# A change to a kernel

A Trainium2 kernel in raw Bass for eight cores. Each change is traced through the code before it is run; then its result is given, and at the end why.

## The inputs

From the reference program:

~~~python
D_MODEL = 1024
BATCH = 1
SEQ = 1024
DEPTH = 1
CTX_LEN = 256
GRID_W = 64
POOL_WIDTH = D_MODEL
POOL_GROUPS = 4
POOL_GROUP_DIM = POOL_WIDTH // POOL_GROUPS
POOL_WINDOWS = (2, 4, 8, 16)
N_HEADS = 16
QK_NOPE = 128
QK_ROPE = 64
V_DIM = 128
Q_LORA = 256
KV_LORA = 128
MLA_WIDTH = N_HEADS * V_DIM
ROPE_THETA = 10000.0
Q_BLOCK = 128
NORM_EPS = 1e-6
IN_SPLITS = (POOL_WIDTH, POOL_WIDTH, Q_LORA, KV_LORA + QK_ROPE, MLA_WIDTH, D_MODEL, D_MODEL)
IN_WIDTH = sum(IN_SPLITS)
kernel_name = "hybrid_pool_mla_prefix_dit_block"
_drawn_inputs = setup_inputs
def setup_inputs(seed: int = 0) -> dict:
    key = jax.random.key(seed)
    ks = jax.random.split(key, 20)
    f32 = jnp.float32
    n = lambda k, shape, s: jax.random.normal(k, shape, f32) * s
    return {
        "x": n(ks[0], (BATCH, SEQ, D_MODEL), 1.0),
        "c": n(ks[1], (BATCH, D_MODEL), 1.0),
        "ctx": n(ks[2], (BATCH, CTX_LEN, D_MODEL), 1.0),
        "c_ctx": n(ks[3], (D_MODEL,), 1.0),
        "ada_w": n(ks[4], (DEPTH, D_MODEL, 3 * D_MODEL), D_MODEL ** -0.5),
        "ada_b": n(ks[5], (DEPTH, 3 * D_MODEL), 0.02),
        "norm_g": 1.0 + n(ks[6], (DEPTH, D_MODEL), 0.05),
        "w_in": n(ks[7], (DEPTH, D_MODEL, IN_WIDTH), D_MODEL ** -0.5),
        "b_gate": n(ks[8], (DEPTH, 2 * D_MODEL), 0.02),
        "w_pool": n(ks[9], (DEPTH, POOL_GROUPS, POOL_GROUP_DIM, POOL_GROUP_DIM), POOL_GROUP_DIM ** -0.5),
        "pool_scale": 1.0 + n(ks[10], (DEPTH, POOL_WIDTH), 0.1),
        "q_norm_g": 1.0 + n(ks[11], (DEPTH, Q_LORA), 0.05),
        "w_qb": n(ks[12], (DEPTH, Q_LORA, N_HEADS * (QK_NOPE + QK_ROPE)), Q_LORA ** -0.5),
        "kv_norm_g": 1.0 + n(ks[13], (DEPTH, KV_LORA), 0.05),
        "w_kvb": n(ks[14], (DEPTH, KV_LORA, N_HEADS * (QK_NOPE + V_DIM)), KV_LORA ** -0.5),
        "w_proj_pool": n(ks[15], (DEPTH, POOL_WIDTH, D_MODEL), POOL_WIDTH ** -0.5),
        "w_proj_mla": n(ks[16], (DEPTH, MLA_WIDTH, D_MODEL), MLA_WIDTH ** -0.5),
        "w_out": n(ks[17], (DEPTH, D_MODEL, D_MODEL), D_MODEL ** -0.5),
        "final_g": 1.0 + n(ks[18], (D_MODEL,), 0.05),
    }
def setup_inputs(seed=0):
    import zlib
    import numpy as np
    out = dict(_drawn_inputs(seed))
    spreads = {}
    factors = {'ctx': 8.0,
     'ada_b': 4.093,
     'norm_g': 2.679,
     'b_gate': 8.0,
     'q_norm_g': 8.0,
     'kv_norm_g': 8.0}
    for name, (base, spread) in spreads.items():
        noise = np.random.default_rng([zlib.crc32(name.encode()), seed]).standard_normal(out[name].shape)
        drawn = base * np.exp(spread * noise) if base else spread * noise
        out[name] = __import__('jax').numpy.asarray(drawn.astype(out[name].dtype))
    for name, factor in factors.items():
        out[name] = (out[name] * factor).astype(out[name].dtype)
    return out
~~~

## The kernel

This version passes the check below. Parts that the changes do not touch are left out, as marked.

~~~python
from contextlib import ExitStack
import numpy as np
import concourse.bass as bass
from concourse import mybir
F32 = mybir.dt.float32
F32R = mybir.dt.float32r
BF16 = mybir.dt.bfloat16
ACT = mybir.ActivationFunctionType
ALU = mybir.AluOpType
AX_X = mybir.AxisListType.X
CORES = 8
P = 128
D = 1024
KT = D // P
SEQ = 1024
CTX = 256
XT = SEQ // P
CT = CTX // P
NKT = XT + CT
KEYS = NKT * P
BANK = 512
HEADS = 16
# ... lines 23 to 26 left out
ROPE = 64
RH = ROPE // 2
# ... lines 29 to 31 left out
KVL = 128
KVW = KVL + ROPE
# ... lines 34 to 42 left out
SCALE = float(NOPE + ROPE) ** -0.5
O_U, O_GP, O_QA = 0, D, 2 * D
O_KV = O_QA + QL
O_GM = O_KV + KVW
# ... lines 47 to 65 left out
RAW_KINDS = ("scale", "shift", "x", "qn", "qr", "kb", "mix", "gate")
# ... lines 67 to 69 left out
FIRST_PIECES = [("scale", 0), ("scale", 1), ("scale", 2), ("scale", 3), ("x", 0), ("shift", 0), ("x", 1), ("shift", 1),
                ("x", 2), ("shift", 2), ("x", 3), ("shift", 3), ("x", 4), ("qa", 0), ("u", 0), ("qn", 0),
                ("qn", 1), ("qr", 0), ("u", 1), ("kb", 0), ("u", 2), ("u", 3)]
# ... lines 73 to 81 left out
AT = {p: i for i, p in enumerate(PIECES)}
SPLIT = [p for p in PIECES if p[0] not in RAW_KINDS]
SPLIT_AT = {p: j for j, p in enumerate(SPLIT)}
# ... lines 85 to 87 left out
HALF_AT = {p: n for n, p in enumerate(HALVES)}
def unit_pieces(unit):
    kind, n = unit
    return [(kind, n * UNIT_PIECES[kind] + j) for j in range(UNIT_PIECES[kind])]
def step_pieces(h):
    units = STEP_UNITS[h] if h < HEADS else TAIL_UNITS if h == HEADS else []
    pieces = [p for u in units for p in unit_pieces(u) if p in SPLIT_AT]
    if HALVED in units:
        del pieces[0]
    if h + 1 < HEADS and HALVED in STEP_UNITS[h + 1]:
        pieces.append(unit_pieces(HALVED)[0])
# ... lines 99 to 105 stand in the diff
LO_COUNT = {}
for _p in SPLIT:
    LO_COUNT[_p] = 1 + sum(1 for q in SPLIT[:SPLIT_AT[_p]] if lo_on_pool(q) == lo_on_pool(_p))
def out_pair(h):
    return (h - 3) // 2 if h >= 3 and h % 2 else None
def turn_group(h):
    return (h - 7) // 4 if h >= 7 and h % 4 == 3 else None
def w_uses():
    uses = [("kv", t) for t in range(NKT - 1)] + [("qa", 0), ("kv", NKT - 1)]
    uses += [("qnT", 0), ("u", 0), ("u", 1), ("qr", 0), ("qr", 1), ("u", 2), ("u", 3)]
    for h in range(HEADS):
# ... lines 117 to 134 left out
W_USES = w_uses()
W_AT = {u: n for n, u in enumerate(W_USES)}
W_BANK = [(n + (n > W_AT["o", PAIRS - 1]) + (n > W_AT["pm", 6])) % 2 for n in range(len(W_USES))]
def used_before(use):
    n = W_AT[use]
    return max((i for i in range(n) if W_BANK[i] == W_BANK[n]), default=None)
T_USES = [("x", n) for n in range(2 * NKT)] + [("win", n) for n in range(4)]
T_USES += [("qn", n) for n in range(HEADS // 4)] + [("q2", n) for n in range(HEADS // 4)]
T_AT = {u: n for n, u in enumerate(T_USES)}
T_PT = len(T_USES)
T_ELSEWHERE = [T_AT["win", n] for n in (2, 3)]
# ... lines 146 to 152 stand in the diff
END_PARTS = ((0, BANK), (BANK, BANK + BANK // 2), (BANK + BANK // 2, D))
S_CHUNKS = ((0, 512), (512, 1024), (1024, KEYS))
ROWS = [("mix", 0), ("mix", 1), ("mp", 0), ("mp", 1), ("mm", 0), ("mm", 1)]
ROW_AT = {r: n for n, r in enumerate(ROWS)}
TANH = [u for u in W_USES if u[0] in ("gm", "gp", "mp", "mm")]
TANH_AT = {u: n for n, u in enumerate(TANH)}
TURNED = [u for u in W_USES if u[0] in ("zT", "zpT", "yT")]
TURNED_AT = {u: n for n, u in enumerate(TURNED)}
TURNED_KINDS = ("zT", "zpT", "yT")
class Chip:
    pass
class Settled:
    def __init__(self, engine, sem):
        self.engine, self.sem, self.n = engine, sem, 0
# ... lines 167 to 174 left out
def build_program(nc, k):
    with ExitStack() as ctx:
        def sb(name, shape, dt=F32, place=ctx):
            return place.enter_context(nc.sbuf_tensor(name, shape, dt))
        def sem(name):
            return ctx.enter_context(nc.semaphore(name))
# ... lines 181 to 204 left out
        kcs = sb("kcs", [P, 2, XT, RH])
        with ExitStack() as place:
# ... lines 207 to 209 left out
        with ExitStack() as place:
# ... lines 211 to 213 left out
        with ExitStack() as place:
            ada_row = sb("ada_row", [P, D], place=place)
        with ExitStack() as place:
            hT = sb("hT", [P, KT, P], place=place)
        row = sb("row", [P, 2, BANK])
        with ExitStack() as place:
            wc = sb("wc", [P, KT, 2, KVW], F32R, place)
            xTH = sb("xTH", [P, XB, BANK], F32R, place)
            xTL = sb("xTL", [P, XB, BANK], F32R, place)
            cond32 = sb("cond32", [P, KT, QUAD], place=place)
        with ExitStack() as place:
            lsq = sb("lsq", [P, NKT, KVL], place=place)
        cTH = sb("cTH", [P, KEYS], F32R)
        cTL = sb("cTL", [P, KEYS], F32R)
        k2H = sb("k2H", [P, KEYS], F32R)
        k2L = sb("k2L", [P, KEYS], F32R)
        ctokH = sb("ctokH", [P, NKT, KVL], F32R)
        ctokL = sb("ctokL", [P, NKT, KVL], F32R)
        with ExitStack() as place:
# ... lines 233 to 239 stand in the diff
        with ExitStack() as place:
            xr = sb("xr", [P, D], place=place)
            xh = sb("xh", [P, D], place=place)
        hTH = sb("hTH", [P, KT, P], F32R)
        hTL = sb("hTL", [P, KT, P], F32R)
        with ExitStack() as early:
# ... lines 246 to 255 stand in the diff
            gtH = sb("gtH", [P, 2, KT, P], F32R, early)
            gtL = sb("gtL", [P, 2, KT, P], F32R, early)
            th_c = sb("th_c", [P, KT, 2], place=early)
            xrH = sb("xrH", [P, D], F32R, early)
# ... lines 260 to 268 stand in the diff
                qn = sb("qn", [P, QL], place=place)
                kvrow = sb("kvrow", [P, KVW], place=place)
            rtmp = sb("rtmp", [P, 4, XT, RH], place=early)
        E = sb("E", [P, KEYS])
        sg = sb("sg", [P, 2, GROUP_COLS])
        th = sb("th", [P, BANK])
        with ExitStack() as place:
            ptH = sb("ptH", [P, NKT, 2 * P], F32R, place)
            ptL = sb("ptL", [P, NKT, 2 * P], F32R, place)
        with ExitStack() as place:
            xo = sb("xo", [P, D], place=place)
# ... lines 280 to 289 left out
        with ExitStack() as place:
            dT = sb("dT", [P, KT, P], place=place)
        with ExitStack() as place:
# ... lines 293 to 300 left out
        psT = [ctx.enter_context(nc.psum_tensor(f"psT{b}", [P, BANK], F32)) for b in range(2)]
# ... lines 302 to 342 left out
        t_ps = sem("t_ps")
        t_hi = sem("t_hi")
        t_free = sem("t_free")
# ... lines 346 to 348 left out
        w_ps = sem("w_ps")
        w_free = sem("w_free")
        hT_ps = sem("hT_ps")
        hT_rdy = sem("hT_rdy")
        hTH_rdy = sem("hTH_rdy")
        hTL_rdy = sem("hTL_rdy")
        gtH_rdy = sem("gtH_rdy")
        kvb_ps = sem("kvb_ps")
        kvrow_rdy = sem("kvrow_rdy")
        kv_rdy = sem("kv_rdy")
        lsq_rdy = sem("lsq_rdy")
        lss_rdy = sem("lss_rdy")
        lrms_rdy = sem("lrms_rdy")
        cn_rdy = sem("cn_rdy")
# ... lines 363 to 377 stand in the diff
        pv_ps = sem("pv_ps")
        olat_rdy = sem("olat_rdy")
        th_rdy = sem("th_rdy")
        zp_rdy = sem("zp_rdy")
        mp_rdy = sem("mp_rdy")
        turnedH = sem("turnedH")
        base_rdy = sem("base_rdy")
        y_rdy = sem("y_rdy")
        gate_used = sem("gate_used")
        r_ps = sem("r_ps")
# ... lines 388 to 403 left out
        def wait_used(eng, p):
# ... lines 405 to 407 left out
            elif kind == "qn":
                eng.wait_ge(t_ps, T_AT["qn", 2 * j + 1] + 1)
            elif kind == "kb":
                eng.wait_ge(l_ps, L_END)
# ... lines 412 to 415 left out
            else:
                last = {"qr": 1, "mix": 1}.get(kind, j if kind in ("u", "qa", "pm") else j // 2)
# ... lines 418 to 438 left out
        def s_bank(b):
            return psS[:, b * BANK:(b + 1) * BANK]
        def end_bank(i):
            c0, c1 = END_PARTS[i]
            return s_bank(i)[:, 0:c1 - c0]
        def turned_rows(m):
            place = (psO[:], psW[0][:], psW[1][:], s_bank(2))[m] if m < 4 else psO[:]
            return place[:, 0:2 * QKT]
        def window_bank(n):
            if n in (2, 3):
                return s_bank(n % 2)
            return (psW if n in (4, 5) else psT)[n % 2][:]
        def window_sums(n, kt):
            return window_bank(n)[:, kt % 2 * 2 * P:(kt % 2 + 1) * 2 * P].rearrange("p (g n) -> p g n", g=2)
        def low_part(engine, p, parts=1):
            engine.wait_ge(hi_rdy, SPLIT_AT[p] + 1)
            step = PW // parts
            for c in range(0, PW, step):
# ... lines 457 to 464 stand in the diff
                i = AT[p]
                if i >= NR:
                    kind, j = old = PIECES[i - NR]
                    if kind == "x":
                        sp.wait_ge(t_ps, 4 * (j + 1))
                        sp.wait_ge(ssq_rdy, 2 * (j + 1) + (2 * j > HALO_AT))
                        if j == 0:
                            sp.wait_ge(xr_rdy, 1)
                    elif kind == "gate":
                        sp.wait_ge(gate_used, 2 * (j + 1))
# ... lines 475 to 478 left out
            def row_of(r):
# ... lines 480 to 484 left out
                sp.dma_start(row[:, n % 2, :], k.rows[n:n + 1, :].to_broadcast([P, BANK])).then_inc(row_in[n % 2], 16)
            sp.dma_start(vt[:], k.vt).then_inc(vt_in, 16)
            for p in PIECES:
# ... lines 488 to 492 left out
                if p == ("qr", 0):
                    sp.dma_start(kcs[:], k.kcs).then_inc(tab_in, 16)
                    sp.dma_start(cinv[:], k.cinv).then_inc(tab_in, 16)
                if p == ("gm", 2):
                    sp.wait_ge(l_ps, L_END)
# ... lines 498 to 503 left out
                if p == ("gate", 3):
                    wait_used(sp, ("pp", 3))
                    sp.dma_start(gate[:], k.gate_b.to_broadcast([P, D])).then_inc(gate_in, 16)
# ... lines 507 to 509 left out
            sp.dma_start(fg[:], k.final_g.to_broadcast([P, D])).then_inc(end_in, 16)
            for c, half_rdy in enumerate((out0_rdy, out1_rdy)):
                sp.wait_ge(half_rdy, 1)
                cc = slice(c * BANK, (c + 1) * BANK)
# ... lines 514 to 516 left out
        def _(pool):
# ... lines 518 to 525 left out
            for j in range(4):
                q = slice(j * QKT, (j + 1) * QKT)
                nc.gpsimd.tensor_tensor(wg[:, q, :], wkv[:, q, :], gain[:, q, 1:2].to_broadcast([P, QKT, KVW]),
# ... lines 529 to 531 left out
                pool.wait_ge(wgH_rdy, 5 + j)
                nc.gpsimd.tensor_tensor(wc[:, q, 1, :], wg[:, q, :], wc[:, q, 0, :].bitcast(F32), ALU.subtract
                                        ).then_inc(wgL_rdy, 1)
            pool.wait_ge(xrH_rdy, 1)
            pool.dma_start(win[:], k.win).then_inc(win_in, 16)
            nc.gpsimd.tensor_tensor(xrL[:], xr[:], xrH[:].bitcast(F32), ALU.subtract).then_inc(xrL_rdy, 1)
            low(("qa", 0))
            low(("u", 0))
            low(("u", 1))
            pool.wait_ge(ctokH_rdy, 1)
            for t in range(0, NKT, 2):
# ... lines 543 to 552 stand in the diff
                    low(p)
        @block.scalar
        def _(act):
            settle = Settled(act, act_step)
            def copy(out, x, scale=1.0):
                return nc.scalar.activation(out, x, ACT.Copy, scale=scale)
            def high(p):
                j = SPLIT_AT[p]
                wait_raw(act, p)
                if j >= NH:
                    wait_used(act, SPLIT[j - NH])
                copy(hi(p), raw(p)).then_inc(hi_rdy, 1)
            def ada_rows(m):
# ... lines 566 to 569 left out
                copy(ada_row[:, j * GD:(j + 1) * GD], s_bank(j % 2 if m < 4 else 2)[:, 0:GD]).then_inc(rows_rdy, 1)
            def turned_x(n):
                act.wait_ge(t_ps, n + 1)
                if n >= XB:
                    act.wait_ge(w_ps, (n - XB) // 2 + 1)
                copy(xTH[:, n % XB, :], psT[n % 2][:]).then_inc(t_hi, 1)
            def windowed(pair):
                for n in range(4 * pair, 4 * pair + 4):
                    if pair:
                        act.wait_ge(win_ps, n - 3)
                    else:
                        act.wait_ge(t_ps, T_AT["win", n] + 1)
# ... lines 582 to 586 left out
            def latents_out(u):
                act.wait_ge(l_ps, u + 1)
                t0, t1 = LATENT_CHUNKS[u]
                copy(cTH[:, t0 * P:t1 * P], s_bank(u % 3)[:, 0:(t1 - t0) * P]).then_inc(l_act, 1)
# ... lines 591 to 597 left out
            for j in range(4):
# ... lines 599 to 604 left out
                q = slice(j * QKT, (j + 1) * QKT)
                copy(wx[:, q, 0, :], wg[:, q, :]).then_inc(wgH_rdy, 1)
# ... lines 607 to 620 left out
            def root(t0, n, done):
                act.wait_ge(ssq_rdy, done)
                rows = P if t0 < NKT else HALO_ROWS
                nc.scalar.activation(rms[0:rows, t0:t0 + n], ssq[0:rows, t0:t0 + n], ACT.Sqrt, scale=1.0 / D,
# ... lines 625 to 645 left out
            copy(hTH[:], hT[:]).then_inc(hTH_rdy, 1)
            high(("u", 0))
            act.wait_ge(kvb_ps, 1)
            copy(kvrow[0:2, :], psO[0:2, 0:KVW]).then_inc(kvrow_rdy, 1)
# ... lines 650 to 655 left out
            def query(n):
                act.wait_ge(t_ps, T_AT["qn", n] + 1)
                copy(qnope[:, 4 * n:4 * n + 4, :], psT[T_AT["qn", n] % 2][:].rearrange("p (a n) -> p a n", n=P)
                     ).then_inc(qn_free, 1)
            query(0)
            act.wait_ge(kv_rdy, 1)
            nc.scalar.activation(lsq[:], kv[:, :, 0:KVL], ACT.Square).then_inc(lsq_rdy, 1)
            query(1)
            act.wait_ge(lss_rdy, 1)
            nc.scalar.activation(lrms[:], lss[:], ACT.Sqrt, scale=1.0 / KVL, bias=eps[:, 0:1]).then_inc(lrms_rdy, 1)
            act.wait_ge(cn_rdy, 1)
            copy(ctokH[:], cn[:]).then_inc(ctokH_rdy, 1)
            query(2)
            query(3)
# ... lines 670 to 691 stand in the diff
                if h:
                    act.wait_ge(t_ps, T_PT + 3 * h)
                nc.scalar.activation(E[:], psS[:, 0:KEYS], ACT.Exp, bias=nmax[:, h:h + 1], accum_out=sums[:, h:h + 1]
                                     ).then_inc(e_rdy, 1)
            for p in step_pieces(0):
                high(p)
            exponent(0)
            def turned_weights(h, c):
                t0, t1 = PT_CHUNKS[c]
                n = 3 * h + c
                act.wait_ge(t_ps, T_PT + n + 1)
                if h >= 2 and h % 2 == 0 and c == 0:
                    act.wait_ge(pv_ps, h // 2)
                copy(ptH[:, t0:t1, (h % 2) * P:(h % 2 + 1) * P],
                     psT[(T_PT + n) % 2][:, 0:(t1 - t0) * P].rearrange("p (a n) -> p a n", n=P)).then_inc(t_hi, 1)
# ... lines 707 to 711 left out
            def turned(use):
                act.wait_ge(w_ps, W_AT[use] + 1)
                copy(turned_tiles(use)[0], bank(use)[:].rearrange("p (a n) -> p a n", n=P)).then_inc(turnedH, 1)
# ... lines 715 to 730 left out
            for h in range(HEADS):
# ... lines 732 to 736 left out
                nxt = step_pieces(h + 1)[:2]
# ... lines 738 to 770 left out
            for i, (c0, c1) in enumerate(END_PARTS):
# ... lines 772 to 781 left out
        def _(dve):
            settle = Settled(dve, dve_step)
            tt, stt, ts = nc.vector.tensor_tensor, nc.vector.scalar_tensor_tensor, nc.vector.tensor_scalar
            def sub_hi(out, x, h):
                return tt(out, x, h.bitcast(F32), ALU.subtract)
# ... lines 787 to 795 left out
            stt(out=cond[:].rearrange("p a j -> p j a"), in0=th_c[:].rearrange("p a j -> p j a"), scalar=1.0,
                in1=vt[:, V_C:V_C + 2 * KT].rearrange("p (j a) -> p j a", j=2), op0=ALU.add, op1=ALU.mult
# ... lines 798 to 801 left out
            nc.vector.tensor_reduce(pick[:], ident[:].rearrange("p (q r) -> p r q", q=QUADS)[:, 0:2, :], AX_X, ALU.add
                                    ).then_inc(pick_rdy, 1)
            def turned_x(n):
                dve.wait_ge(t_hi, n + 1)
                sub_hi(xTL[:, n % XB, :], psT[n % 2][:], xTH[:, n % XB, :]).then_inc(t_free, 1)
            def modulation(m):
                dve.wait_ge(ada_ps, m + 1)
                q = slice(m % 4 * QKT, (m % 4 + 1) * QKT)
# ... lines 810 to 812 left out
                step = stt(out=out, in0=parts, scalar=0.5,
                           in1=vt[:, bias:bias + QKT].unsqueeze(2).to_broadcast([P, QKT, 2]), op0=ALU.mult,
                           op1=ALU.add)
# ... lines 816 to 820 left out
                stt(out=gain[:, q, :], in0=out, scalar=1.0,
                    in1=vt[:, ng:ng + QKT].unsqueeze(2).to_broadcast([P, QKT, 2]), op0=ALU.add, op1=ALU.mult
                    ).then_inc(scale_rdy, 1)
                dve.wait_ge(scale_rdy, m + 1)
            def gained_weights(m):
                if m == 0:
                    dve.wait_ge(kv_in, 16)
                q = slice(m * QKT, (m + 1) * QKT)
                tt(wg[:, q, :], wkv[:, q, :], gain[:, q, 0:1].to_broadcast([P, QKT, KVW]), ALU.mult
                   ).then_inc(wg_rdy, 1)
            def gained_low(m):
                q = slice(m * QKT, (m + 1) * QKT)
                dve.wait_ge(wgH_rdy, m + 1)
                sub_hi(wx[:, q, 1, :], wg[:, q, :], wx[:, q, 0, :]).then_inc(wgL_rdy, 1)
# ... lines 835 to 841 left out
            def latents_of(t):
                dve.wait_ge(w_ps, W_AT["kv", t] + 1)
                ps = bank(("kv", t))
                settle(ts(kv[:, t, :], ps[:, 0:KVW], rstd[:, t:t + 1], None, ALU.mult))
                stt(out=kv[:, t, :], in0=ps[:, KVW:2 * KVW], scalar=rstd[:, t:t + 1], in1=kv[:, t, :], op0=ALU.mult,
                    op1=ALU.add).then_inc(w_free, 1)
            def windowed(pair):
                for n in range(4 * pair, 4 * pair + 4):
                    dve.wait_ge(gtH_rdy, 2 * n + 2)
                    for kt in (n % 4 * 2, n % 4 * 2 + 1):
                        last = stt(out=gtL[:, :, kt, :], in0=window_sums(n, kt), scalar=gain[:, kt, 0:1],
                                   in1=gtH[:, :, kt, :].bitcast(F32), op0=ALU.mult, op1=ALU.subtract)
                    last.then_inc(win_free if pair else t_free, 1)
            def own_tokens(j):
                dve.wait_ge(shift_rdy, j + 1)
                for kt in range(j * QKT, (j + 1) * QKT):
                    last = ts(hT[:, kt, :], psS[:, kt * P:(kt + 1) * P], gain[:, kt, 0:1], mod_shift[:, kt, 0:1],
                              ALU.mult, ALU.add)
                if j == 3:
                    last.then_inc(hT_rdy, 1)
            def inverse_rms(t0, n):
                rows = P if t0 < NKT else HALO_ROWS
                settle(nc.vector.reciprocal(rstd[0:rows, t0:t0 + n], rms[0:rows, t0:t0 + n]))
# ... lines 865 to 872 left out
            for t in range(2, NKT):
# ... lines 874 to 886 left out
                if t == HALO_AT + 1:
                    rows = slice(0, HALO_ROWS)
# ... lines 889 to 892 left out
                    r = slice(LO_ROWS, HALO_ROWS)
                    sub_hi(xhH[r, :], xh[r, :], xhH[r, :]).then_inc(xhL_rdy, 1)
# ... lines 895 to 897 left out
            sub_hi(hTL[:], hT[:], hTH[:]).then_inc(hTL_rdy, 1)
# ... lines 899 to 905 left out
            settle(nc.vector.tensor_copy(kvb[:].rearrange("p a n -> p (a n)"), s_bank(2)[:, 0:2 * KVW]))
# ... lines 907 to 912 left out
            dve.wait_ge(w_free, W_AT["kv", NKT - 1] + 1)
            tt(kv[:, 0:XT, :], kv[:, 0:XT, :], kvb[:, 0:1, :].to_broadcast([P, XT, KVW]), ALU.add)
            tt(kv[:, XT:, :], kv[:, XT:, :], kvb[:, 1:2, :].to_broadcast([P, CT, KVW]), ALU.add).then_inc(kv_rdy, 1)
# ... lines 916 to 919 left out
            dve.wait_ge(lsq_rdy, 1)
            nc.vector.tensor_reduce(lss[:], lsq[:], AX_X, ALU.add).then_inc(lss_rdy, 1)
            dve.wait_ge(kv_rdy, 1)
            dve.wait_ge(lrms_rdy, 1)
            settle(nc.vector.reciprocal(lrstd[:], lrms[:]))
            tt(cn[:], kv[:, :, 0:KVL], lrstd[:].unsqueeze(2).to_broadcast([P, NKT, KVL]), ALU.mult).then_inc(cn_rdy, 1)
            dve.wait_ge(tab_in, 32)
            branch_in(0)
            first, second = kv[:, 0:XT, KVL:KVL + RH], kv[:, 0:XT, KVL + RH:KVW]
            tt(rtmp[:, 0], first, kcs[:, 0], ALU.mult)
# ... lines 930 to 947 stand in the diff
                    dve.wait_ge(qr_rdy, 1)
                ps = bank(("qr", c))[:].rearrange("p (h b r) -> p h b r", b=2, r=RH)
                cos, sin = (kcs[:, i, 0:1, :].to_broadcast([P, 8, RH]) for i in range(2))
                tt(rtmp[:, 0], ps[:, :, 0], cos, ALU.mult)
                tt(rtmp[:, 1], ps[:, :, 1], sin, ALU.mult)
                tt(rtmp[:, 2], ps[:, :, 1], cos, ALU.mult)
# ... lines 954 to 962 stand in the diff
                dve.wait_ge(l_act, L_Q + n + 1)
                stt(out=qtL[:, 4 * n:4 * n + 4, :], in0=s_bank((L_Q + n) % 3).rearrange("p (a n) -> p a n", a=4),
# ... lines 965 to 977 stand in the diff
            query_rotary(1)
            query_low(3)
            query_rotary(2)
            query_rotary(3)
            windowed(1)
            low(("u", 3))
            def maximum(h):
                dve.wait_ge(s_ps, h + 1)
                nc.vector.tensor_reduce(nmax[:, h:h + 1], psS[:, 0:KEYS], AX_X, ALU.max, negate=True
                                        ).then_inc(nmax_rdy, 1)
# ... lines 988 to 990 left out
            for p in step_pieces(0):
                low(p)
            def turned_weights(h, c):
                t0, t1 = PT_CHUNKS[c]
                n = 3 * h + c
                dve.wait_ge(t_hi, 2 * NKT + n + 1)
                cols = slice((h % 2) * P, (h % 2 + 1) * P)
                sub_hi(ptL[:, t0:t1, cols], psT[(T_PT + n) % 2][:, 0:(t1 - t0) * P].rearrange(
                    "p (a n) -> p a n", n=P), ptH[:, t0:t1, cols]).then_inc(t_free, 1)
# ... lines 1000 to 1003 left out
            def evacuate(use):
                kind, n = use
                ps = bank(use)
                cc = slice(n % 2 * BANK, (n % 2 + 1) * BANK)
                if kind not in TURNED_KINDS:
                    dve.wait_ge(w_ps, W_AT[use] + 1)
                if kind == "o":
                    dve.wait_ge(e_rdy, 2 * n + 2)
                    settle(nc.vector.reciprocal(rinv[:, 2 * n:2 * n + 2], sums[:, 2 * n:2 * n + 2]))
                    for j in range(2):
                        h = 2 * n + j
                        s = slice(h % HG * P, (h % HG + 1) * P)
# ... lines 1016 to 1018 left out
                elif kind in TURNED_KINDS:
                    dve.wait_ge(turnedH, TURNED_AT[use] + 1)
                    H, L = turned_tiles(use)
                    sub_hi(L, ps[:].rearrange("p (a n) -> p a n", n=P), H).then_inc(w_free, 1)
# ... lines 1023 to 1025 left out
                elif kind == "mix":
                    r = wait_row(use)
                    tt(pooled[:, cc], ps[:], r, ALU.mult).then_inc(w_free, 1)
                elif kind == "gm":
                    dve.wait_ge(th_rdy, TANH_AT[use] + 1)
                    stt(out=sg[:, n % 2, :], in0=th[:], scalar=1.0, in1=ps[:], op0=ALU.add, op1=ALU.mult
                        ).then_inc(w_free, 1)
                elif kind == "gp":
                    dve.wait_ge(th_rdy, TANH_AT[use] + 1)
                    stt(out=th[:], in0=th[:], scalar=1.0, in1=ps[:], op0=ALU.add, op1=ALU.mult).then_inc(w_free, 1)
# ... lines 1036 to 1040 left out
                elif kind in ("mp", "mm"):
                    r = wait_row(use)
                    wait_th(dve, TANH_AT[use])
                    tt(th[:], ps[:], r, ALU.add).then_inc(w_free, 1)
                elif kind == "pm":
                    if n < 2:
                        nc.vector.tensor_copy(ymla[:, cc], ps[:]).then_inc(w_free, 1)
                    else:
                        tt(ymla[:, cc], ymla[:, cc], ps[:], ALU.add).then_inc(w_free, 1)
                elif kind == "gate":
                    if n == 0:
                        dve.wait_ge(gate_in, 16)
                    stt(out=gate[:, cc], in0=ps[:], scalar=0.5, in1=gate[:, cc], op0=ALU.mult, op1=ALU.add
                        ).then_inc(w_free, 1)
            def gate_sum(j):
                wait_raw(dve, ("gate", j))
                for a in range(2):
# ... lines 1058 to 1063 left out
                    stt(out=gacc[:], in0=w, scalar=c, in1=gacc[:], op0=ALU.mult, op1=ALU.add).then_inc(gate_used, 1)
            def gated_pool(c):
                dve.wait_ge(th_rdy, TANH_AT["mp", c] + 1)
                cc = slice(c * BANK, (c + 1) * BANK)
                stt(out=ypool[:, cc], in0=th[:], scalar=1.0, in1=ypool[:, cc], op0=ALU.add, op1=ALU.mult
                    ).then_inc(mp_rdy, 1)
            for h in range(HEADS):
# ... lines 1071 to 1087 left out
                for p in step_pieces(1)[:2] + step_pieces(2)[:2] if h == 1 else step_pieces(h + 1)[:2] if h else []:
# ... lines 1089 to 1094 left out
            def merged_base(c):
                cc = slice(c * BANK, (c + 1) * BANK)
                dve.wait_ge(th_rdy, TANH_AT["mm", c] + 1)
                settle(stt(out=ymla[:, cc], in0=mmt[:, cc], scalar=1.0, in1=ymla[:, cc], op0=ALU.add, op1=ALU.mult))
                tt(ypool[:, cc], ypool[:, cc], ymla[:, cc], ALU.add).then_inc(base_rdy, 1)
            def merged(c):
                cc, use = slice(c * BANK, (c + 1) * BANK), ("pm", 6 + c)
                dve.wait_ge(base_rdy, c + 1)
                dve.wait_ge(w_ps, W_AT[use] + 1)
                stt(out=ymla[:, cc], in0=mmt[:, cc], scalar=1.0, in1=bank(use)[:], op0=ALU.add, op1=ALU.mult
                    ).then_inc(w_free, 1)
                dve.wait_ge(w_free, W_AT[use] + 1)
                tt(ymla[:, cc], ymla[:, cc], ypool[:, cc], ALU.add).then_inc(y_rdy, 1)
# ... lines 1108 to 1120 left out
            for i, (c0, c1) in enumerate(END_PARTS):
                cc = slice(c0, c1)
                dve.wait_ge(r_ps, i + 1)
                settle(stt(out=res[:, cc], in0=end_bank(i), scalar=0.5, in1=gate[:, cc], op0=ALU.mult, op1=ALU.mult))
                tt(res[:, cc], res[:, cc], xo[:, cc], ALU.add).then_inc(res_rdy, 1)
                dve.wait_ge(res_rdy, i + 1)
                settle(tt(resg[:, cc], res[:, cc], fg[:, cc], ALU.mult))
            dve.wait_ge(fss_rdy, len(END_PARTS))
            nc.vector.tensor_reduce(frms[:, 0:1], fsq[:], AX_X, ALU.add).then_inc(frms_rdy, 1)
# ... lines 1130 to 1134 left out
        def _(pe):
            mm = nc.tensor.matmul
            def turn(out, x):
                return nc.tensor.transpose(out, x, ident[:])
            def w_bank(use):
                n = used_before(use)
                if n is not None:
                    pe.wait_ge(w_free, n + 1)
                return bank(use)
            def t_bank(n):
                if n >= 2:
                    old = n - 4 if n - 2 in T_ELSEWHERE else n - 2
                    if old < T_PT and T_USES[old][0] == "qn":
                        pe.wait_ge(qn_free, T_USES[old][1] + 1)
                    else:
                        pe.wait_ge(t_free, t_freed(old))
                return psT[n % 2]
# ... lines 1152 to 1158 stand in the diff
                if m == 0:
                    pe.wait_ge(pick_rdy, 1)
                if m > 4:
                    pe.wait_ge(shift_rdy, m - 4)
                for i in range(QKT):
                    o = m % 4 * QKT + i
                    last = mm(turned_rows(m)[:, 2 * i:2 * (i + 1)], ada_row[:, o * P:(o + 1) * P], pick[:], start=True,
                              stop=True)
                last.then_inc(ada_ps, 1)
            def ada(m):
                p = ("scale" if m < 4 else "shift", m % 4)
# ... lines 1170 to 1174 left out
                ps = s_bank(m % 2 if m < 4 else 2)
                for kt in range(KT):
                    q = slice(kt % QUADS * QUAD, (kt % QUADS + 1) * QUAD)
# ... lines 1178 to 1182 left out
            def warm(n):
                for _ in range(n):
                    mm(psT[1][:, 0:P], ones[:].to_broadcast([P, P]), ones[:].to_broadcast([P, P]), start=True,
# ... lines 1186 to 1191 left out
            def latents_of(t):
                if t:
                    pe.wait_ge(wgL_rdy, 4 if t < XT else 8)
                pe.wait_ge(t_free, 2 * t + 2)
                w = wx if t < XT else wc
                ps = w_bank(("kv", t))
                for kt in range(KT):
                    if t == 0 and kt % QKT == 0:
                        pe.wait_ge(wgL_rdy, kt // QKT + 1)
                    b, f = (2 * t + kt // 4) % XB, slice(kt % 4 * P, (kt % 4 + 1) * P)
                    mm(ps[:, 0:2 * KVW], xTH[:, b, f], w[:, kt].rearrange("p a n -> p (a n)"), start=(kt == 0),
                       stop=False)
                    last = mm(ps[:, 0:KVW], xTL[:, b, f], w[:, kt, 0, :], start=False, stop=(kt == KT - 1))
                last.then_inc(w_ps, 1)
            def turn_tokens(t):
                wait_raw(pe, ("x", t // 2))
                for half in range(2):
                    ps = t_bank(2 * t + half)
                    for f in range(4):
                        kt = 4 * half + f
                        last = turn(ps[:, f * P:(f + 1) * P], x_tile(t)[:, kt * P:(kt + 1) * P])
                    last.then_inc(t_ps, 1)
# ... lines 1214 to 1217 left out
            for t in range(2, NKT):
# ... lines 1219 to 1223 left out
                if t == 3:
                    pe.wait_ge(xr_rdy, 1)
                    for kt in range(KT):
                        last = turn(psS[:, kt * P:(kt + 1) * P], xr[:, kt * P:(kt + 1) * P])
# ... lines 1228 to 1230 left out
            def windowed(n):
                pair = n // 4
                if n in (0, 1):
                    t_bank(T_AT["win", n])
                if n == 4:
                    pe.wait_ge(w_free, W_AT["qr", 1] + 1)
                if n in (6, 7):
                    pe.wait_ge(t_free, t_freed(T_AT["q2", n - 4]))
                ps = window_bank(n)
                for i in range(2):
                    kt = n % 4 * 2 + i
                    c, q = slice(kt * P, (kt + 1) * P), slice(2 * pair * P, 2 * (pair + 1) * P)
# ... lines 1243 to 1246 left out
                last.then_inc(win_ps if pair else t_ps, 1)
            def branch_in(g):
                p = ("u", g)
                wait_lo(pe, p)
                if g < 2:
                    pe.wait_ge(t_free, T_AT["win", 3] + 1)
# ... lines 1253 to 1255 left out
                for kt in range(KT):
                    w = slice(kt * GD, (kt + 1) * GD)
# ... lines 1258 to 1261 left out
            for kt in range(KT):
                last = mm(psO[0:2, 0:KVW], mod_shift[:, kt, :], wkv[:, kt, :], start=(kt == 0), stop=(kt == KT - 1))
# ... lines 1264 to 1268 left out
            for kt in range(KT):
                w = slice(kt * QL, (kt + 1) * QL)
# ... lines 1271 to 1274 left out
            for j in range(2):
                last = mm(s_bank(2)[:, j * KVW:(j + 1) * KVW], ident[0:2, j:j + 1].to_broadcast([2, P]),
# ... lines 1277 to 1281 left out
            for i in range(QLT):
                last = turn(ps[:, i * P:(i + 1) * P], qn[:, i * P:(i + 1) * P])
# ... lines 1284 to 1290 left out
            def turn_latents():
                pe.wait_ge(cn_rdy, 1)
                for u in range(L_KR):
                    ps = l_bank(u)
                    t0, t1 = LATENT_CHUNKS[u]
                    for t in range(t0, t1):
                        last = turn(ps[:, (t - t0) * P:(t - t0 + 1) * P], cn[:, t, :])
                    last.then_inc(l_ps, 1)
            pe.wait_ge(w_free, W_AT["qnT", 0] + 1)
            for n in range(HEADS // 4):
                p = ("qn", n // 2)
                wait_raw(pe, p)
                ps = t_bank(T_AT["qn", n])
# ... lines 1304 to 1307 left out
                                  stop=(kt == QLT - 1))
                last.then_inc(t_ps, 1)
                if n == 3:
                    turn_latents()
                if n % 2:
                    branch_in(n // 2)
            p = ("qr", 0)
            wait_raw(pe, p)
            for c in range(2):
                ps = w_bank(("qr", c))
                for kt in range(QLT):
# ... lines 1319 to 1333 stand in the diff
            for n in range(HEADS // 4):
                ps = l_bank(L_Q + n)
                pe.wait_ge(qn_free, n + 1)
                for i in range(4):
                    h = 4 * n + i
# ... lines 1339 to 1350 stand in the diff
                    windowed(n + 4)
            def scores(h):
                if h:
# ... lines 1354 to 1360 stand in the diff
                    mm(out, qtH[:, h, :], cTH[:, c], start=True, stop=False)
                    mm(out, qtH[:, h, :], cTL[:, c], start=False, stop=False)
                    mm(out, qtL[:, h, :], cTH[:, c], start=False, stop=False)
                    mm(out, q2T[:, h, :], k2H[:, c], start=False, stop=False)
                    last = mm(out, q2T[:, h, :], k2L[:, c], start=False, stop=True)
                last.then_inc(s_ps, 1)
            scores(0)
            branch_in(2)
            branch_in(3)
            def turn_weights(h, chunks):
                pe.wait_ge(e_rdy, h + 1)
                for c in chunks:
                    t0, t1 = PT_CHUNKS[c]
                    ps = t_bank(T_PT + 3 * h + c)
                    for t in range(t0, t1):
                        last = turn(ps[:, (t - t0) * P:(t - t0 + 1) * P], E[:, t * P:(t + 1) * P])
                    last.then_inc(t_ps, 1)
            def values(pair):
                pe.wait_ge(t_free, t_freed(T_PT + 6 * (pair + 1) - 1))
# ... lines 1380 to 1396 left out
            def turn_four(use, x, c0):
                ps = w_bank(use)
                for i in range(4):
                    last = turn(ps[:, i * P:(i + 1) * P], x[:, c0 + i * P:c0 + (i + 1) * P])
                last.then_inc(w_ps, 1)
            def project(use, H, L, tiles=range(KT)):
                kind, n = use
                ps = w_bank(use)
                for kt in tiles:
# ... lines 1406 to 1409 left out
                    w = slice(f * BANK, (f + 1) * BANK)
# ... lines 1411 to 1413 left out
            def project_group(use, heads=range(HG)):
# ... lines 1415 to 1418 left out
                for f in heads:
                    w = slice(f * BANK, (f + 1) * BANK)
# ... lines 1421 to 1423 left out
            def work(use):
# ... lines 1425 to 1439 left out
                elif kind == "mix":
# ... lines 1441 to 1444 left out
                    for g in (2 * n, 2 * n + 1):
                        for a in range(2):
                            w = slice((2 * g + a) * GD, (2 * g + a + 1) * GD)
# ... lines 1448 to 1450 left out
                elif kind == "gate":
# ... lines 1452 to 1454 left out
                    mm(ps[:], ones[:].to_broadcast([P, P]), gacc[:, n * BANK:(n + 1) * BANK], start=True,
# ... lines 1456 to 1490 left out
            for a in range(2):
                pe.wait_ge(w_free, W_AT["yT", a] + 1)
                for c in range(2):
                    p = ("wo", 2 * a + c)
                    wait_lo(pe, p)
                    for i, (c0, c1) in enumerate(END_PARTS):
                        if c0 // BANK != c:
                            continue
                        for f in range(4):
                            kt, w = 4 * a + f, slice(f * BANK + c0 - c * BANK, f * BANK + c1 - c * BANK)
# ... lines 1501 to 1509 left out
STREAM_AT = {p: n for n, p in enumerate(STREAMED)}
def rope_tables():
    half = ROPE // 2
    inv = (1.0 / (np.float32(10000.0) ** (np.arange(0, half, 2, dtype=np.float32) / np.float32(half)))
# ... lines 1514 to 1518 left out
def windows(core):
# ... lines 1520 to 1523 left out
    for g, w in enumerate(WINDOWS):
# ... lines 1525 to 1532 left out
def feature_tiles(w, t0, n, c0, width):
    part = w[t0 * P:(t0 + n) * P, c0:c0 + width]
    return part.reshape(n, P, width).transpose(1, 0, 2).reshape(P, n * width)
def kernel(x, c, ctx, c_ctx, ada_w, ada_b, norm_g, w_in, b_gate, w_pool, pool_scale, q_norm_g, w_qb,
# ... lines 1537 to 1544 left out
    quarter = ROPE // 4
    rot = np.concatenate([np.arange(quarter) + o * quarter for o in (0, 2, 1, 3)])
    heads_q = w_qb.reshape(QL, HEADS, NOPE + ROPE)
    q_nope = heads_q[:, :, :NOPE].reshape(QL, HEADS * NOPE)
    q_rope = heads_q[:, :, NOPE:][:, :, rot].reshape(QL, HEADS * ROPE)
    heads_kv = w_kvb.reshape(KVL, HEADS, NOPE + VD)
    w_kv = np.concatenate([w_in[:, O_KV:O_KV + KVL], w_in[:, O_KV + KVL:O_KV + KVW][:, rot]], axis=1)
    def piece(p):
# ... lines 1553 to 1563 left out
        if kind == "qr":
            return feature_tiles(q_rope, 0, QLT, 0, D)
        if kind == "kb":
            return heads_kv[:, :, :NOPE].transpose(2, 1, 0).reshape(NOPE, HEADS * KVL)
# ... lines 1568 to 1581 left out
    shared = {
        "stream": np.stack([piece(p) for p in STREAMED]),
        "vt": np.concatenate(vectors).reshape(V_END, P).T, "ident": np.eye(P, dtype=np.float32),
        "wkv": feature_tiles(w_kv, 0, KT, 0, KVW).reshape(P, KT, KVW),
# ... lines 1586 to 1590 left out
    for core in range(CORES):
        order = [(core + i) % XT for i in range(XT)]
# ... lines 1593 to 1614 left out
~~~

## The check

Each version is built for the chip and then run in the instruction-level simulator with its race detector on. The run must end, and the outputs must be finite and agree with the reference within bounds. A version can fail by a data race, a semaphore race, a deadlock, NaN or inf, wrong values, a read of memory that it has not written, or a refusal by the build. The simulator fills memory that was never written with NaN and refuses most reads of bytes that still belong to an earlier tile.

## Change 1, to the kernel above

~~~diff
--- before.py
+++ after.py
@@ -99,7 +99,7 @@
     return pieces
 POOL_LOW = {("qa", 0), ("u", 0), ("u", 1), ("u", 2)}
 for _h in range(HEADS):
-    POOL_LOW.update(step_pieces(_h)[0::2])
+    POOL_LOW.update(step_pieces(_h)[0 if _h else 1::2])
 POOL_LOW.update([("mm", 3), ("pm", 6), ("wo", 0), ("wo", 1)])
 def lo_on_pool(p):
     return p in POOL_LOW
@@ -146,7 +146,7 @@
 PT_CHUNKS = ((0, 4), (4, 8), (8, NKT))
 LATENT_CHUNKS = PT_CHUNKS
 L_KR = len(LATENT_CHUNKS)
-L_Q = L_KR + NKT // 2
+L_Q = L_KR + len(LATENT_CHUNKS)
 L_END = L_Q + HEADS // 4
 SHIFT_AT = (2, 4, 6, 8)
 HALO_AT = 7
@@ -233,7 +233,7 @@
             wkv = sb("wkv", [P, KT, KVW], place=place)
             kv = sb("kv", [P, NKT, KVW], place=place)
             cn = sb("cn", [P, NKT, KVL], place=place)
-            kr = sb("kr", [P, NKT, ROPE], place=place)
+            kr = sb("kr", [P, NKT, 2, ROPE], place=place)
         qtH = sb("qtH", [P, HEADS, P], F32R)
         qtL = sb("qtL", [P, HEADS, P], F32R)
         q2T = sb("q2T", [P, HEADS, P], F32R)
@@ -246,10 +246,7 @@
             with ExitStack() as place:
                 wx = sb("wx", [P, KT, 2, KVW], F32R, place)
             with ExitStack() as place:
-                krH = sb("krH", [P, NKT, 2, ROPE], F32R, place)
-                krL = sb("krL", [P, NKT, 2, ROPE], F32R, place)
-            with ExitStack() as place:
-                q2 = sb("q2", [P, HEADS, 2, ROPE], F32R, place)
+                qr = sb("qr", [P, HEADS, 2, ROPE], place=place)
             sb("wx_place", [P, 2 * KT * KVW], place=early)
             with ExitStack() as place:
                 wg = sb("wg", [P, KT, KVW], place=place)
@@ -260,9 +257,7 @@
             xrL = sb("xrL", [P, D], F32R, early)
             xhH = sb("xhH", [P, D], F32R, early)
             win = sb("win", [P, 2, GROUPS * P], F32R, early)
-            with ExitStack() as place:
-                kvb = sb("kvb", [P, 2, KVW], place=place)
-            qr = sb("qr", [P, HEADS, ROPE], place=early)
+            kvb = sb("kvb", [P, 2, KVW], place=early)
             qnT = sb("qnT", [P, QLT, P], place=early)
             with ExitStack() as place:
                 junk = sb("junk", [P, D], BF16, place)
@@ -363,15 +358,14 @@
         ctokH_rdy = sem("ctokH_rdy")
         ctokL_rdy = sem("ctokL_rdy")
         kr_rdy = sem("kr_rdy")
-        krH_rdy = sem("krH_rdy")
-        krL_rdy = sem("krL_rdy")
+        kr2_rdy = sem("kr2_rdy")
         l_ps = sem("l_ps")
         l_act = sem("l_act")
         l_dve = sem("l_dve")
         qrms_rdy = sem("qrms_rdy")
         qr_rdy = sem("qr_rdy")
         q2H_rdy = sem("q2H_rdy")
-        q2L_rdy = sem("q2L_rdy")
+        qr2_rdy = sem("qr2_rdy")
         s_ps = sem("s_ps")
         nmax_rdy = sem("nmax_rdy")
         e_rdy = sem("e_rdy")
@@ -457,8 +451,8 @@
                 cols = slice(c, c + step)
                 last = engine.tensor_tensor(lo(p)[:, cols], raw(p)[:, cols], hi(p)[:, cols].bitcast(F32), ALU.subtract)
             return last
-        def l_dve_count(u):
-            return min(u + 1, L_KR) + max(0, u + 1 - L_Q)
+        def twice(x):
+            return x.rearrange("p a b -> p (a b)")
         @block.sync
         def _(sp):
             def piece(p):
@@ -543,10 +537,6 @@
                 last = nc.gpsimd.tensor_tensor(ctokL[:, t:t + 2, :], cn[:, t:t + 2, :],
                                                ctokH[:, t:t + 2, :].bitcast(F32), ALU.subtract)
             last.then_inc(ctokL_rdy, 1)
-            half = HEADS // 2
-            pool.wait_ge(q2H_rdy, 1)
-            nc.gpsimd.tensor_tensor(q2[:, 0:half, 1, :], qr[:, 0:half, :], q2[:, 0:half, 0, :].bitcast(F32),
-                                    ALU.subtract).then_inc(q2L_rdy, 1)
             low(("u", 2))
             for h in range(HEADS + 1):
                 for p in step_pieces(h):
@@ -670,22 +660,30 @@
             for u in range(L_KR):
                 latents_out(u)
             act.wait_ge(kr_rdy, 1)
-            copy(krH[:], kr[:].unsqueeze(2).to_broadcast([P, NKT, 2, ROPE])).then_inc(krH_rdy, 1)
+            copy(kr[:, :, 1, :], kr[:, :, 0, :]).then_inc(kr2_rdy, 1)
             high(("u", 2))
             for u in range(L_KR, L_Q):
                 act.wait_ge(l_ps, u + 1)
-                t0, b = 2 * (u - L_KR), s_bank(u % 3)
-                copy(k2H[:, t0 * P:(t0 + 2) * P], b[:, 0:2 * P])
-                copy(k2L[:, t0 * P:(t0 + 2) * P], b[:, 2 * P:4 * P]).then_inc(l_act, 1)
+                t0, t1 = LATENT_CHUNKS[u - L_KR]
+                copy(k2H[:, t0 * P:t1 * P], s_bank(u % 3)[:, 0:(t1 - t0) * P]).then_inc(l_act, 1)
             for n in range(HEADS // 4):
-                if n == 1:
-                    act.wait_ge(qr_rdy, 2)
-                    copy(q2[:, :, 0, :], qr[:]).then_inc(q2H_rdy, 1)
+                if n < 2:
+                    h8 = slice(8 * n, 8 * n + 8)
+                    act.wait_ge(qr_rdy, n + 1)
+                    copy(qr[:, h8, 1, :], qr[:, h8, 0, :]).then_inc(qr2_rdy, 1)
                 u = L_Q + n
                 act.wait_ge(l_ps, u + 1)
                 nc.scalar.activation(qtH[:, 4 * n:4 * n + 4, :], s_bank(u % 3).rearrange("p (a n) -> p a n", a=4),
                                      ACT.Identity, scale=vt[:, V_KG:V_KG + 1]).then_inc(l_act, 1)
+            def query_rotary(n):
+                act.wait_ge(t_ps, T_AT["q2", n] + 1)
+                copy(q2T[:, 4 * n:4 * n + 4, :], psT[T_AT["q2", n] % 2][:].rearrange("p (a n) -> p a n", n=P)
+                     ).then_inc(q2H_rdy, 1)
+            query_rotary(0)
+            query_rotary(1)
             high(("u", 3))
+            query_rotary(2)
+            query_rotary(3)
             windowed(1)
             def exponent(h):
                 act.wait_ge(nmax_rdy, h + 1)
@@ -930,18 +928,15 @@
             tt(rtmp[:, 1], second, kcs[:, 1], ALU.mult)
             tt(rtmp[:, 2], second, kcs[:, 0], ALU.mult)
             settle(tt(rtmp[:, 3], first, kcs[:, 1], ALU.mult))
-            tt(kr[:, 0:XT, 0:RH], rtmp[:, 0], rtmp[:, 1], ALU.subtract)
-            tt(kr[:, 0:XT, RH:ROPE], rtmp[:, 2], rtmp[:, 3], ALU.add)
-            nc.vector.tensor_copy(kr[:, XT:, :], kv[:, XT:, KVL:KVW]).then_inc(kr_rdy, 1)
+            tt(kr[:, 0:XT, 0, 0:RH], rtmp[:, 0], rtmp[:, 1], ALU.subtract)
+            tt(kr[:, 0:XT, 0, RH:ROPE], rtmp[:, 2], rtmp[:, 3], ALU.add)
+            nc.vector.tensor_copy(kr[:, XT:, 0, :], kv[:, XT:, KVL:KVW]).then_inc(kr_rdy, 1)
             for u in range(L_KR):
                 dve.wait_ge(l_act, u + 1)
                 t0, t1 = LATENT_CHUNKS[u]
                 sub_hi(cTL[:, t0 * P:t1 * P], s_bank(u % 3)[:, 0:(t1 - t0) * P], cTH[:, t0 * P:t1 * P]
                        ).then_inc(l_dve, 1)
             branch_in(1)
-            dve.wait_ge(krH_rdy, 1)
-            tt(krL[:], kr[:].unsqueeze(2).to_broadcast([P, NKT, 2, ROPE]), krH[:].bitcast(F32), ALU.subtract
-               ).then_inc(krL_rdy, 1)
             def rotate(c):
                 dve.wait_ge(w_ps, W_AT["qr", c] + 1)
                 if c:
@@ -954,9 +949,15 @@
                 tt(rtmp[:, 3], ps[:, :, 0], sin, ALU.mult).then_inc(w_free, 1)
                 dve.wait_ge(w_free, W_AT["qr", c] + 1)
                 h8 = slice(8 * c, 8 * c + 8)
-                tt(qr[:, h8, 0:RH], rtmp[:, 0], rtmp[:, 1], ALU.subtract)
-                tt(qr[:, h8, RH:ROPE], rtmp[:, 2], rtmp[:, 3], ALU.add).then_inc(qr_rdy, 1)
+                tt(qr[:, h8, 0, 0:RH], rtmp[:, 0], rtmp[:, 1], ALU.subtract)
+                tt(qr[:, h8, 0, RH:ROPE], rtmp[:, 2], rtmp[:, 3], ALU.add).then_inc(qr_rdy, 1)
+            dve.wait_ge(kr_rdy, 1)
             rotate(0)
+            for u in range(L_KR, L_Q):
+                dve.wait_ge(l_act, u + 1)
+                t0, t1 = LATENT_CHUNKS[u - L_KR]
+                sub_hi(k2L[:, t0 * P:t1 * P], s_bank(u % 3)[:, 0:(t1 - t0) * P], k2H[:, t0 * P:t1 * P]
+                       ).then_inc(l_dve, 1)
             rotate(1)
             dve.wait_ge(ctokL_rdy, 1)
             def query_low(n):
@@ -965,13 +966,11 @@
                     scalar=vt[:, V_KG:V_KG + 1], in1=qtH[:, 4 * n:4 * n + 4, :].bitcast(F32), op0=ALU.mult,
                     op1=ALU.subtract).then_inc(l_dve, 1)
             def query_rotary(n):
-                dve.wait_ge(t_ps, T_AT["q2", n] + 1)
-                nc.vector.tensor_copy(q2T[:, 4 * n:4 * n + 4, :],
-                                      psT[T_AT["q2", n] % 2][:].rearrange("p (a n) -> p a n", n=P)).then_inc(t_free, 1)
+                dve.wait_ge(q2H_rdy, n + 1)
+                low_rows = q2T[ROPE:P, 4 * n:4 * n + 4, :]
+                sub_hi(low_rows, psT[T_AT["q2", n] % 2][ROPE:P, :].rearrange("p (a n) -> p a n", n=P), low_rows
+                       ).then_inc(t_free, 1)
             query_low(0)
-            half = HEADS // 2
-            dve.wait_ge(q2H_rdy, 1)
-            sub_hi(q2[:, half:, 1, :], qr[:, half:, :], q2[:, half:, 0, :]).then_inc(q2L_rdy, 1)
             query_low(1)
             query_low(2)
             query_rotary(0)
@@ -1152,7 +1151,7 @@
             def l_bank(u):
                 if u >= 3:
                     pe.wait_ge(l_act, u - 2)
-                    pe.wait_ge(l_dve, l_dve_count(u - 3))
+                    pe.wait_ge(l_dve, u - 2)
                 return s_bank(u % 3)
             def turn_rows(m):
                 pe.wait_ge(rows_rdy, m + 1)
@@ -1319,15 +1318,12 @@
                     last = mm(ps[:], qnT[:, kt, :], raw(p)[:, kt * D + c * BANK:kt * D + (c + 1) * BANK],
                               start=(kt == 0), stop=(kt == QLT - 1))
                 last.then_inc(w_ps, 1)
-            pe.wait_ge(krL_rdy, 1)
+            pe.wait_ge(kr2_rdy, 1)
             for u in range(L_KR, L_Q):
                 ps = l_bank(u)
-                t0 = 2 * (u - L_KR)
-                for i, part in enumerate((krH, krL)):
-                    for t in range(2):
-                        o = 2 * i + t
-                        last = turn(ps[:, o * P:(o + 1) * P],
-                                    part[:, t0 + t, :, :].rearrange("p a b -> p (a b)").bitcast(F32))
+                t0, t1 = LATENT_CHUNKS[u - L_KR]
+                for t in range(t0, t1):
+                    last = turn(ps[:, (t - t0) * P:(t - t0 + 1) * P], twice(kr[:, t, :, :]))
                 last.then_inc(l_ps, 1)
             p = ("kb", 0)
             wait_raw(pe, p)
@@ -1339,12 +1335,11 @@
                     last = mm(ps[:, i * P:(i + 1) * P], raw(p)[:, h * KVL:(h + 1) * KVL], qnope[:, h, :], start=True,
                               stop=True)
                 last.then_inc(l_ps, 1)
-            pe.wait_ge(q2L_rdy, 2)
+            pe.wait_ge(qr2_rdy, 2)
             for n in range(HEADS // 4):
                 ps = t_bank(T_AT["q2", n])
                 for i in range(4):
-                    last = turn(ps[:, i * P:(i + 1) * P],
-                                q2[:, 4 * n + i, :, :].rearrange("p a b -> p (a b)").bitcast(F32))
+                    last = turn(ps[:, i * P:(i + 1) * P], twice(qr[:, 4 * n + i, :, :]))
                 last.then_inc(t_ps, 1)
                 if n % 2:
                     windowed(n + 3)
@@ -1354,7 +1349,7 @@
                     pe.wait_ge(e_rdy, h)
                 else:
                     pe.wait_ge(l_act, L_END)
-                    pe.wait_ge(l_dve, l_dve_count(L_END - 1))
+                    pe.wait_ge(l_dve, L_END)
                     pe.wait_ge(t_free, t_freed(T_AT["q2", HEADS // 4 - 1]))
                 for c0, c1 in S_CHUNKS:
                     out, c = psS[:, c0:c1], slice(c0, c1)
~~~

### Trace

1. Hunks in order.
- `POOL_LOW`: the step 0 slice starts at 1, so the low halves of step 0 swap between Pool and the vector engine.
- `L_Q`: 3+5=8 becomes 3+3=6, so `L_END` goes from 12 to 10.
- `kr`: gains a doubled axis, 2560 to 5120 bytes per partition.
- `krH`, `krL` and `q2` go; `qr` takes their place over `wx`, doubled, 8192 bytes.
- `kvb` moves to `early`; the old `qr` over it goes.
- Semaphores: `krH_rdy`, `krL_rdy` and `q2L_rdy` go; `kr2_rdy` and `qr2_rdy` come; `q2H_rdy` changes meaning.
- `l_dve_count` goes; `twice` comes.
- Pool loses the `q2` subtraction. Scalar doubles `kr` and `qr`, writes `k2H` and the whole of `q2T`. Vector writes `k2L` and rows 64..127 of `q2T`.
- PE: the `l_bank` wait, the transposes of `kr` and `qr`, and the `scores(0)` waits change.

2. Arithmetic. Is the product the same? Before, `q2T` held the high part in rows 0..63 and the low part in rows 64..127, and `k2H`/`k2L` held the key's high and low parts in both halves. Now `twice(kr[:, t, :, :])` turns the fp32 key, present in both halves. `copy(k2H...)` rounds it and `sub_hi(k2L...)` keeps the rest. For queries, scalar writes the rounded value to all 128 rows, then `sub_hi(low_rows, psT[...][ROPE:P, :]..., low_rows)` replaces rows 64..127 by x minus the rounded x. It reads and writes the same element in place. Same layout, same sums.

3. Operand rules. In `low_rows` all operands start at partition 64, with one input in PSUM and one in SBUF, and the output in SBUF. That is one PSUM tensor input, within the limit the Trainium skill's "PSUM — Partial Sum Buffer" gives for VectorE. Pool gets no PSUM operand. `kr[:, t, :, :]` is 2x64 contiguous, so `twice` gives [128,128], and the identity is fp32. `[0 if _h else 1::2]` parses as a slice with a conditional start.

4. Counts of `l_ps`, `l_act`, `l_dve`. Uses 0..2 are latents, 3..5 keys, 6..9 queries. `l_ps`: 3+3+4=10. `l_act`: 3 from `latents_out`, 3 from `k2H`, 4 from `qtH`, 10. `l_dve`: 3 from `cTL`, 3 from `k2L`, 4 from `query_low`, 10. `L_END`=10 agrees with `scores(0)`, and with the sync waits on `l_ps`. For `l_bank`, u=3 asks both for 1, u=6 for 4 (key use 3), u=9 for 7 (`query_low(0)`). Each is exactly the freeing of use u-3 in bank u%3. Chunk widths are 512, 512 and 256 columns, at most one bank.

5. Is there a cycle? PE runs `qr` c=0,1, then waits `kr2_rdy`. Scalar reaches that after `latents_out` and `kr_rdy`, which vector gives before `cTL`. Vector then does `branch_in(1)`, `rotate(0)` (giving `qr_rdy` 1), `k2L` on `l_act` 4..6, and `rotate(1)`. Scalar's `k2H` needs only `l_ps` 4..6, and these need `l_dve` up to 3. Scalar n=0 waits `qr_rdy` 1, already given before `k2L`; n=1 waits `qr_rdy` 2, after `k2L` 5, whose `l_act` 6 precedes n=0. PE at u=6 needs `l_dve` 4, given after `rotate(0)`. PE at u=9 needs `l_dve` 7: `query_low(0)` on `l_act` 7, issued at n=0. No wait points forward in a loop.

6. The tail of that chain. PE waits `qr2_rdy` 2, given at n=1. `("q2",0)` is index 28, old 26 a `qn`; 29 has old 27; 30 has old 28, so `t_free` comes from vector's `query_rotary(0)`. That needs `q2H_rdy` 1, given by scalar on `t_ps` 29. Vector runs `query_low(2)` first, needing `l_act` 9, which scalar has given before any `query_rotary`. Scalar puts `high(("u", 3))` between rotary 1 and 2; its slot wait is in lines partly left out, but it names an earlier split piece, and `qa`, `u` 0 and `u` 1 are all used on PE before this point. One `t_free` per `q2` use remains, so `t_freed` keeps its count.

7. PSUM sharing. Could scalar and vector read one bank together? For `k2`, vector waits `l_act` u+1 after scalar's copy of that bank. For `q2`, vector waits `q2H_rdy` n+1. PE's rewrite needs both `l_act` and `l_dve`, or `t_free`. Closed by those waits.

8. SBUF overlay of `kr`. `wkv`, `kv`, `cn`, `kr` lie in a closed stack: 6144+7680+5120+5120=24064 bytes. `qtH`, `qtL`, `q2T` follow over the same base, 24576 bytes, so no byte of growth escapes. `kr` spans 18944..24064, under `q2T` (16384..24576), which also covers the end of `cn`. Does scalar write `q2T` too early now that it does so instead of vector? It waits `t_ps` for the `q2` turn. PE finished the `kr` and `cn` turns before that, in order as "TensorE: Matmul & The Clock Gate" states for matmuls. The last reader of `cn` is Pool, for `ctokL`. Vector waits `ctokL_rdy` before `query_low(0)`; that gives `l_dve` 7; PE waits it at u=9, ahead of every `q2` turn. So Pool's read is ordered before scalar's write.

9. `qtH` over `wkv` and `kv`: scalar has waited `kr_rdy`, after the last `kv` read. `qtL` over `kv` and `cn`: vector has `kr_rdy`, `ctokL_rdy` and `l_act`.

10. `qr` over `wx` (8192 of 12288 bytes). Vector's first write is in `rotate(0)`, after `w_ps` of every `kv` use, so PE has read `wx`. Next owner: `E`, written by `exponent(0)` after `nmax_rdy`, hence after `scores(0)` and all `q2` turns. `kvb` shrinks that stretch by 2560 bytes and shifts `qnT`, `junk` and `rtmp` alike, which keeps `rtmp` over the same neighbours. Later tensors over that region are in lines left out.

11. Removed waits. `krH_rdy` also kept `rotate(0)` from overwriting `rtmp` before the `kr` sums had read it. The added `dve.wait_ge(kr_rdy, 1)` does that job; `rotate(1)` keeps `qr_rdy` 1. The `w_free` wait before the `qr` sums covers the products. `kr[:, :, 1, :]` and `qr[:, h8, 1, :]` are written before `kr2_rdy` and `qr2_rdy` 2, so no turn reads unwritten bytes. No printed line still names a removed buffer or semaphore.

12. `POOL_LOW`. `LO_COUNT` is computed from `lo_on_pool`, so counts follow the swap; both engines walk `step_pieces(0)` in order. Pool's earlier `low(("u", 2))` still waits `hi_rdy`. The low-slot reuse waits are left out. Piece 1 was vector's at the same place before, and piece 0 needs an older slot than it.

13. Weighing. No fault is found on printed lines. The riskiest new access is scalar's write of `q2T` over `cn` and `kr`, closed by `pe.wait_ge(l_dve, u - 2)` at u=9 and `act.wait_ge(t_ps, T_AT["q2", n] + 1)`. What remains open is the unseen slot waits for step 0 and the unseen overlays after `early`. The forecast is a pass.

Verdict before the run: it passes the check (chance of passing: 84 in 100).

### Result

The version passed the check.

## Why change 1 passed

A near version failed with a data race:

~~~text
RaceCondition: Single-core race (core 0)
READ(kvb) without proper synchronization with prior op WRITE(qnT) which is DVE instruction #91, but this READ is only synchronized with DVE instructions through #90.
Prior Instruction I-1105 : DVE TensorScalarPtr wait:S[w_ps]>=12 out=[dt.float32@qnT_set:[[256, 128], [1, 128]]] in=[dt.float32@psW1_set:[[512, 128], [1, 128]], dt.float32@qgs_set:[[2, 128], [1, 1]]] op0=AluOpType.mult reverse0=False op1=AluOpType.bypass reverse1=False apply_transpose=False is_tensor_scalar_addr=False is_scalar_tensor_tensor=False is_tensor_tensor_scan=False negate_second_output=False 
[cut]
~~~

From that version to this one:

~~~diff
--- before.py
+++ after.py
@@ -258,6 +258,5 @@
             xhH = sb("xhH", [P, D], F32R, early)
             win = sb("win", [P, 2, GROUPS * P], F32R, early)
-            with ExitStack() as place:
-                kvb = sb("kvb", [P, 2, KVW], place=place)
+            kvb = sb("kvb", [P, 2, KVW], place=early)
             qnT = sb("qnT", [P, QLT, P], place=early)
             with ExitStack() as place:
@@ -953,4 +952,5 @@
                 tt(qr[:, h8, 0, 0:RH], rtmp[:, 0], rtmp[:, 1], ALU.subtract)
                 tt(qr[:, h8, 0, RH:ROPE], rtmp[:, 2], rtmp[:, 3], ALU.add).then_inc(qr_rdy, 1)
+            dve.wait_ge(kr_rdy, 1)
             rotate(0)
             for u in range(L_KR, L_Q):
~~~

The easiest break lies in moving `qr`. In the kernel before the change `kvb` sat in a closed `ExitStack`, and the next tensor, `qr` (4096 bytes per partition), lay over it. `qnT` began behind `qr`, so it never met `kvb`.

Change 1 moves `qr` over `wx`. Had `kvb` kept its closed scope, `qnT` would begin on its bytes. The near version does that. Its message names the prior op as DVE #91, writing `qnT` after `w_ps` 12, the `("qnT", 0)` use. It names the later access as a read of `kvb`, ordered only through DVE #90. The reader is cut; it is likely one of the two `tt(kv...)` adds that take `kvb`.

`qnT` holds 256 floats, 1024 bytes, of the 1536 that `kvb` fills. With that prior write, the read would find `qnT` values, so a further wait would not restore them (not run).

`kvb = sb("kvb", [P, 2, KVW], place=early)` keeps both live at separate addresses. The rule comes from the code: a closed scope hands its bytes to the next tensor, so that tensor must not be written before the last read of `kvb`, and `qnT` is. The message shows the overlap. The diff's other line, `dve.wait_ge(kr_rdy, 1)`, stands after the `kvb` adds in the vector program, so it cannot remove this fault; it guards `rtmp`, as step 11 says. "VectorE: DVE Perf Modes" adds that program order alone does not protect a same-engine read after write.

On a chip. No chip run of this version is shown, and a pass in the simulator leaves that open.

The trace in hindsight. The forecast was right. Steps 4 to 8 decided it: 10 counts each on `l_ps`, `l_act` and `l_dve`, and the `l_dve` 7 chain that orders Pool's `cn` read, all recount correctly.

Step 10 is thin where it mattered. It saw `kvb` only as a layout shift of 2560 bytes (4096 less 1536, correct) and never asked whether `qnT` would overwrite it before the adds. Its "Next owner: `E`" falls short: `E` takes 5120 bytes, so the upper part of the 8192 bytes of `qr` passes to the tensor after `E`, `sg`. Its "keeps `rtmp` over the same neighbours" is unproved: `E` and what follows stay fixed while `rtmp` moves down.

Steps 6, 10 and 12 rested partly on left-out lines. The passing run settles those slot waits and overlays for the simulator only.

To carry over. When a tensor that served as the cover of a closed scope is moved or removed, find which tensor now starts on those bytes and check that its first write follows the last read of the old one.
